# A change to a kernel

A Trainium2 kernel in Tile. Each change is traced through the code before it is run; then its result is given, and at the end why.

## The inputs

From the reference program:

~~~python
D_MODEL = 1024
BATCH = 1
SEQ = 256
DEPTH = 1
DEC_BATCH = 1
DEC_SEQ = 2048
PAST_LEN = 512
GRID_W = 64
N_HEADS = 4
HEAD_DIM = 64
V_DIM = 2 * HEAD_DIM
ATTN_WIDTH = N_HEADS * V_DIM
QK_WIDTH = N_HEADS * 2 * HEAD_DIM
N_FOUR_GROUPS = 4
FOUR_GROUP = 128
FOUR_WIDTH = N_FOUR_GROUPS * FOUR_GROUP
PROJ_WIDTH = 2 * QK_WIDTH + ATTN_WIDTH + FOUR_WIDTH
MIX_WIDTH = ATTN_WIDTH + FOUR_WIDTH
D_FF = 4 * D_MODEL
ROPE_BASE = 10000.0
ROPE_AXIS_DIM = HEAD_DIM // 2
Q_BLOCK = 128
EPS = 1e-6
kernel_name = "hybrid_diffattn_fnet_prefix_dit_step"
_drawn_inputs = setup_inputs
def setup_inputs(seed: int = 0) -> dict:
    key = jax.random.key(seed)
    ks = jax.random.split(key, 24)
    f32 = jnp.float32
    nrm = lambda k, shape, s: (jax.random.normal(k, shape, f32) * s)
    return {
        'x_prompt': nrm(ks[0], (BATCH, SEQ, D_MODEL), 1.0),
        'x_sample': nrm(ks[1], (DEC_BATCH, DEC_SEQ, D_MODEL), 1.0),
        'c': nrm(ks[2], (DEC_BATCH, D_MODEL), 1.0),
        'cache_k': nrm(ks[3], (DEC_BATCH, DEPTH, PAST_LEN, N_HEADS, 2, HEAD_DIM), 1.0),
        'cache_v': nrm(ks[4], (DEC_BATCH, DEPTH, PAST_LEN, N_HEADS, V_DIM), 1.0),
        'c_ctx': nrm(ks[5], (D_MODEL,), 1.0),
        'w_mod': nrm(ks[6], (DEPTH, D_MODEL, 6 * D_MODEL), 0.5 * D_MODEL ** -0.5),
        'b_mod': nrm(ks[7], (DEPTH, 6 * D_MODEL), 0.02),
        'norm1_g': 1.0 + nrm(ks[8], (DEPTH, D_MODEL), 0.02),
        'w_in': nrm(ks[9], (DEPTH, D_MODEL, PROJ_WIDTH), D_MODEL ** -0.5),
        'q_norm_g': 1.0 + nrm(ks[10], (DEPTH, HEAD_DIM), 0.02),
        'k_norm_g': 1.0 + nrm(ks[11], (DEPTH, HEAD_DIM), 0.02),
        'lambda_q1': nrm(ks[12], (DEPTH, HEAD_DIM), 0.1),
        'lambda_k1': nrm(ks[13], (DEPTH, HEAD_DIM), 0.1),
        'lambda_q2': nrm(ks[14], (DEPTH, HEAD_DIM), 0.1),
        'lambda_k2': nrm(ks[15], (DEPTH, HEAD_DIM), 0.1),
        'subln_g': 1.0 + nrm(ks[16], (DEPTH, V_DIM), 0.02),
        'w_four': nrm(ks[17], (DEPTH, N_FOUR_GROUPS, FOUR_GROUP, FOUR_GROUP), FOUR_GROUP ** -0.5),
        'w_out': nrm(ks[18], (DEPTH, MIX_WIDTH, D_MODEL), MIX_WIDTH ** -0.5),
        'norm2_g': 1.0 + nrm(ks[19], (DEPTH, D_MODEL), 0.02),
        'w1': nrm(ks[20], (DEPTH, D_MODEL, D_FF), D_MODEL ** -0.5),
        'w2': nrm(ks[21], (DEPTH, D_FF, D_MODEL), D_FF ** -0.5),
    }
def setup_inputs(seed=0):
    import zlib
    import numpy as np
    out = dict(_drawn_inputs(seed))
    spreads = {}
    factors = {'cache_k': 4.783,
     'cache_v': 4.024,
     'norm1_g': 3.117,
     'q_norm_g': 8.0,
     'k_norm_g': 2.759,
     'lambda_q1': 8.0,
     'lambda_k1': 3.667,
     'lambda_q2': 64.0,
     'lambda_k2': 8.0,
     'subln_g': 23.943,
     'norm2_g': 6.17}
    for name, (base, spread) in spreads.items():
        noise = np.random.default_rng([zlib.crc32(name.encode()), seed]).standard_normal(out[name].shape)
        drawn = base * np.exp(spread * noise) if base else spread * noise
        out[name] = __import__('jax').numpy.asarray(drawn.astype(out[name].dtype))
    for name, factor in factors.items():
        out[name] = (out[name] * factor).astype(out[name].dtype)
    return out
~~~

## The kernel

This version passes the check below. Parts that the changes do not touch are left out, as marked.

~~~python
import math
from contextlib import ExitStack
import numpy as np
import concourse.bass as bass
import concourse.tile as tile
from concourse import mybir
from concourse.masks import make_identity
F32 = mybir.dt.float32
F32R = mybir.dt.float32r
AF = mybir.ActivationFunctionType
ALU = mybir.AluOpType
AX = mybir.AxisListType
PSUM = bass.MemoryType.PSUM
DRAM = bass.MemoryType.DRAM
P = 128
D = 1024
KD = D // P
NP = 256
NS = 2048
NT = NP + NS
# ... lines 21 to 23 left out
EPS = 1e-6
LAM_INIT = 0.8 - 0.6 * math.exp(-0.3 * 0)
GRID_W = 64
TSTEP, TPROMPT, AVS = 5.2, 1.3, 6
FULL = (4, 14)
def f32(ap):
    return ap.bitcast(F32)
def body(tc, a, out):
    nc = tc.nc
    ctx = ExitStack()
    with ctx:
        const = ctx.enter_context(tc.tile_pool(name="const", bufs=1))
        dram = ctx.enter_context(tc.tile_pool(name="dram", bufs=1, space=DRAM))
        def cst(name, shape, dt=F32):
            return const.tile(shape, dt, tag=name, name=name)
        def scratch(name, shape):
            return dram.tile(shape, F32, tag=name, name=name)
        fp, fs = scratch("fp", [NP, 512]), scratch("fs", [NS, 512])
        vs = scratch("vs", [NS, 512])
        NK = (PAST + NS, NP)
# ... lines 44 to 50 stand in the diff
        HB = NT // 2
        hop = [[scratch(f"hd{p}_{b}", [P, 4, 384]) for b in range(3)] for p in range(8)]
        t6d = [scratch(f"t6_{k}", [P, 512]) for k in range(16)]
        sop = [[scratch(f"sd{p}_{b}", [P, 16, 384]) for b in range(3)] for p in range(8)]
        ident = cst("ident", [P, P])
        make_identity(nc, ident)
        mhalf = cst("mhalf", [P, 16])
        nc.vector.memset(mhalf, -0.5)
        ones = cst("ones", [P, 1])
        nc.vector.memset(ones, 1.0)
        modc = cst("modc", [P, 48, 2])
        scale1 = cst("scale1", [P, KD, 2])
        scale2 = cst("scale2", [P, KD, 2])
        cols = cst("cols", [P, P])
        qg, kg = cst("qg", [P, P]), cst("kg", [P, P])
        nlam = cst("nlam", [P, 1])
        def pow_mhalf(dst, src, n):
            nc.gpsimd.tensor_tensor(dst, src, mhalf[:, :n], op=ALU.pow)
        def mm3(ps, lh, ll, rh, rl, first, last):
            nc.tensor.matmul(ps, lh, rh, start=first, stop=False)
            nc.tensor.matmul(ps, lh, rl, start=False, stop=False)
            nc.tensor.matmul(ps, ll, rh, start=False, stop=last)
        def setup_small(pool, pps):
            rows = pool.tile([P, P], F32, tag="t2", name="rows", bufs=6)
# ... lines 75 to 81 left out
            e = pool.tile([16, P], F32, tag="t2", name="e", bufs=6)
# ... lines 83 to 86 left out
            pr = pps.tile([P, P], F32, tag="pg", name="pr")
# ... lines 88 to 97 left out
            lq = pool.tile([P, 4, 64], F32, tag="t2", name="lq", bufs=6)
# ... lines 99 to 106 left out
        wmod = a["w_mod"][0].rearrange("(k p) n -> p k n", p=P)
        def mod_load(pool, gi):
            w = [pool.tile([P, 2, 512], F32, tag="st4", name=f"wm{gi}_{i}") for i in range(4)]
            for i in range(4):
                nc.sync.dma_start(w[i], wmod[:, 2 * i:2 * i + 2, gi * 512:gi * 512 + 512])
            return w
# ... lines 113 to 115 left out
        def mod_group(t2, pps, gi, w):
            pr = pps.tile([P, 512], F32, tag="pg", name=f"pr{gi}")
# ... lines 118 to 121 left out
            pm = pps.tile([P, 4, 2], F32, tag="pm", name=f"pm{gi}")
# ... lines 123 to 125 left out
        def mod_group_v(t2, pps, gi, w):
            pm = pps.tile([P, 4, 2], F32, tag="pm", name=f"pm{gi}")
# ... lines 128 to 138 left out
        def mk_scale(dst, c0, gcol):
            nc.vector.tensor_scalar_add(dst, modc[:, c0:c0 + KD, :], 1.0)
            nc.vector.tensor_mul(dst, dst, cols[:, gcol:gcol + KD].unsqueeze(2).to_broadcast([P, KD, 2]))
        def mk_gate(pps, dst, c0, s, halves=(0, 1)):
            for hf in halves:
                pg = pps.tile([P, 512], F32, tag="pg", name=f"pg{c0}_{s}_{hf}", bufs=1)
                for j in range(4):
                    col = modc[:, c0 + hf * 4 + j, s:s + 1]
                    nc.tensor.matmul(pg[:, j * P:(j + 1) * P], col.to_broadcast([P, P]), ident, start=True, stop=True)
                nc.scalar.copy(dst[:, hf * 512:hf * 512 + 512], pg)
        def norm(pool, xt, nm, dst=None):
            junk = pool.tile([P, D], mybir.dt.bfloat16, tag="nsq", name=f"nsq{nm}", bufs=1)
            ss = pool.tile([P, 1], F32, tag="nss", name=f"nss{nm}")
            nc.scalar.activation(junk, xt, AF.Square, accum_out=ss)
            nc.vector.tensor_scalar(ss, ss, 1.0 / D, EPS, op0=ALU.mult, op1=ALU.add)
            rs = pool.tile([P, 1], F32, tag="nrs", name=f"nrs{nm}")
            pow_mhalf(rs, ss, 1)
            nc.vector.tensor_scalar_mul(xt if dst is None else dst, xt, rs)
        def mod_T(pool, pps, xn, scale, shift0, s, nm, bufs=1):
            hT = pool.tile([P, KD, P], F32, tag="hT", name=f"hT{nm}", bufs=bufs)
            for b in range(2):
                pt = pps.tile([P, 4, P], F32, tag="pt", name=f"pt{nm}_{b}")
                for j in range(4):
                    k = b * 4 + j
                    nc.tensor.transpose(pt[:, j, :], xn[:, k * P:(k + 1) * P], ident)
                for j in range(4):
                    k = b * 4 + j
# ... lines 166 to 182 stand in the diff
                nc.sync.dma_start(X[i], (a["x_prompt"][0][i * P:i * P + P] if i < 2 else
                                         a["x_sample"][0][i * P - NP:i * P - NP + P]))
            def transposed(i):
                s = 1 if i < 2 else 0
                hT = mod_T(p1, pp, X.pop(i), scale1, 0, s, f"a{i}")
                hh = p1.tile([P, KD, P], F32R, tag="hh", name=f"hh{i}")
                hl = p1.tile([P, KD, P], F32R, tag="hl", name=f"hl{i}")
                nc.vector.tensor_copy(hh, hT)
                nc.vector.tensor_sub(hl, hT, f32(hh))
                HH[i] = hh, hl
            def proj(i, g):
                ps = pp.tile([P, 512], F32, tag="pj", name=f"pj{i}_{g}", bufs=4)
                hh, hl = HH[i]
# ... lines 196 to 225 stand in the diff
                                             gt[:, 0:64].unsqueeze(1).to_broadcast([P, 8, 64]))
                        if m == 1:
                            nc.sync.dma_start(out[2][i * P:i * P + P], o)
                    else:
                        tb = p1.tile([P, P], F32, tag="tb", name=f"tb{i}_{m}")
                        nc.vector.tensor_mul(tb, rp, gt)
                        nc.vector.tensor_mul(o.rearrange("p (g d) -> p g d", d=64),
                                             qn.rearrange("p (g d) -> p g d", d=64),
                                             tb[:, 0:64].unsqueeze(1).to_broadcast([P, 8, 64]))
                        t = t2(f"qt{i}_{m}")
                        tv = t.rearrange("p (g x h j) -> p x g h j", x=2, h=2, j=16)
                        qv = qn.rearrange("p (g x h j) -> p x g h j", x=2, h=2, j=16)
                        bv = tb[:, 64:128].rearrange("p (x h j) -> p x h j", h=2, j=16)
                        for x in range(2):
                            nc.vector.tensor_mul(tv[:, x], qv[:, x, :, ::-1, :],
# ... lines 241 to 247 stand in the diff
                    nc.tensor.transpose(pt[:, h, :], src[:, h * P:h * P + P], ident)
                hi, lo = t2r(f"{nm}h"), t2r(f"{nm}l")
                ptf = pt.rearrange("p h t -> p (h t)")
                nc.scalar.copy(hi, ptf)
                nc.vector.tensor_sub(lo, ptf, f32(hi))
                return [f32(x).rearrange("p (h t) -> p h t", h=H) for x in (hi, lo)]
            def k_store(s, kt, hl):
                for m in range(2):
# ... lines 256 to 275 stand in the diff
            def v_post(i):
                s = 1 if i < 2 else 0
                n = i if s else i - 2
                ps = PJ.pop((i, 2))
# ... lines 280 to 350 stand in the diff
                proj(i, 1)
                qk_T(i - 1)
                squares(i, 1)
                proj(i, 2)
                qk_post(i)
                v_post(i)
                proj(i, 3)
                f_post(i)
                if i % 2 and mg < 12:
# ... lines 360 to 406 stand in the diff
                    if d is None:
                        continue
                    py = pp.tile([P, 512], F32, tag="y", name="py")
# ... lines 410 to 513 stand in the diff
                    self.s, self.h, self.nm = s, h, f"{'sp'[s]}{h}"
                    self.nk = NK[s]
                    self.nkt, self.nbk = self.nk // P, (self.nk + 511) // 512
                    self.ng = (NS, NP)[s] // 256
                    self.tok0 = (NP, 0)[s] // P
                    self.hc = slice(h * P, h * P + P)
                def load_k(self):
                    self.KS = []
                    for m in range(2):
                        t = ak.tile([P, self.nk], F32R, tag=f"KS{m}_{self.s}", name=f"KS{m}{self.nm}")
                        nc.sync.dma_start(f32(t), kd[self.s][self.h, m])
                        self.KS.append(t)
                def load_v(self):
                    s, h = self.s, self.h
                    self.V = ak.tile([P, self.nkt, 2, P], F32R, tag=f"V_{s}", name=f"V{self.nm}")
                    nc.sync.dma_start(f32(self.V), vd[s][h])
                    self.vf = {}
                    if not s:
                        for kb in FULL:
                            t = ak.tile([P, 2, P], F32, tag=f"vf{kb}", name=f"vf{kb}{self.nm}")
# ... lines 534 to 536 left out
            class Group:
# ... lines 538 to 547 left out
                def fill(self, j, m, b):
                    if m == 0 and b == 0:
                        nm = f"{self.nm}_{j}"
                        self.mx[j] = at.tile([P, 2, 8], F32, tag="mx", name=f"mx{nm}", bufs=4)
                        self.sm[j] = at.tile([P, 2, 8], F32, tag="smx", name=f"sm{nm}", bufs=4)
# ... lines 553 to 563 left out
                def exp(self, j, m, b):
# ... lines 565 to 572 left out
                    else:
                        x = int(c0 >= PCUT)
                        if (j, x) not in self.p1:
                            self.p1[j, x] = at.tile([P, min(nk, (PCUT, 2560 - PCUT)[x])], F32, tag=f"P1{x}_{self.hd.s}", name=f"P1{nm}_{x}")
                        dst = self.p1[j, x][:, c0 - x * PCUT:c0 - x * PCUT + w]
                    nc.scalar.activation(dst, S, AF.Exp, bias=self.mx[j][:, m, 6:7], accum_out=self.sm[j][:, m, b:b + 1])
                def combine(self, j):
# ... lines 580 to 584 left out
                    for x in range(2):
                        lo, hi = (0, PCUT)[x], min(nk, (PCUT, 2560)[x])
# ... lines 587 to 592 left out
                def tr(self, kb):
                    pt = pS.tile([P, 4, P], F32, tag="pt", name=f"pt{self.nm}_{kb}", bufs=2)
# ... lines 595 to 609 left out
                        self.po = pS.tile([P, 512], F32, tag="po", name=f"po{self.nm}")
# ... lines 611 to 706 left out
        NF = DFF // P // 2
        ms1 = ctx.enter_context(tc.tile_pool(name="m_s1", bufs=2, side="right"))
        w1s = a["w1"][0].rearrange("(k p) f -> p k f", p=P)
        RAW, HR = {}, {}
# ... lines 711 to 714 left out
            t = ms1.tile([P, 512], F32, tag="raw", name=nm, bufs=8)
# ... lines 716 to 730 left out
        with ExitStack() as c4:
            wp = c4.enter_context(tc.tile_pool(name="o_w", bufs=1))
            t4 = c4.enter_context(tc.tile_pool(name="o_t", bufs=2))
# ... lines 734 to 740 left out
                w = t4.tile([P, D], F32, tag="wr", name=f"wo{k}", bufs=3)
# ... lines 742 to 757 left out
                pm = pp.tile([P, 4, P], F32, tag="pm", name=f"pmx{i}", bufs=1)
# ... lines 759 to 769 left out
                po = pp.tile([P, 512], F32, tag="po", name=f"po4_{i}_{hf}", bufs=3)
# ... lines 771 to 813 left out
        ms2 = ctx.enter_context(tc.tile_pool(name="m_s2", bufs=2, side="right", reuse_waits="tile"))
        OPB, AHEAD = 9, 6
# ... lines 816 to 818 left out
        def op(nm, shared=True):
            if shared:
                return [ms2.tile([P, 512], F32R, tag=f"op{x}", name=f"op{x}{nm}", bufs=OPB) for x in "hl"]
# ... lines 822 to 851 left out
            hi, lo = (pool.tile([P, 2, 384], F32R, tag=f"s{x}", name=f"s{x}{m}", bufs=bufs) for x in "hl")
# ... lines 853 to 863 left out
        with ExitStack() as c5:
            hp = c5.enter_context(tc.tile_pool(name="m_h", bufs=1, reuse_waits="tile"))
            t5 = c5.enter_context(tc.tile_pool(name="m_t", bufs=2, reuse_waits="tile"))
            pp = c5.enter_context(tc.tile_pool(name="m_p", bufs=2, space=PSUM))
            WO, HO, PSB, U, G = {}, {}, {}, {}, {}
# ... lines 869 to 911 left out
            def squares():
                for q, nm, z in SQ:
                    g = t5.tile([P, 384], F32, tag=f"g{nm}", name=f"g{nm}_{q}")
                    nc.scalar.activation(g, z, AF.Relu)
                    nc.scalar.activation(g, g, AF.Square)
                    G[q, nm] = g
                SQ.clear()
# ... lines 919 to 1013 left out
        with ExitStack() as c6:
            wk = own["wk"] = c6.enter_context(tc.tile_pool(name="y_w", bufs=2, reuse_waits="tile"))
            t6 = own["t6"] = c6.enter_context(tc.tile_pool(name="y_t", bufs=2, reuse_waits="tile"))
            pp = c6.enter_context(tc.tile_pool(name="y_p", bufs=2, space=PSUM, reuse_waits="tile"))
# ... lines 1018 to 1057 left out
            PREP, BLOCKS = {}, {6: 1, 5: 2, 7: 2, 4: 2}
# ... lines 1059 to 1072 left out
                        ps = [pp.tile([P, 512], F32, tag="ps", name=f"ps{i}_{b}_{j}", bufs=6) for j in range(3)]
# ... lines 1074 to 1156 left out
~~~

## The check

Each version is built for the chip and then run in the instruction-level simulator with its race detector on. The run must end, and the outputs must be finite and agree with the reference within bounds. A version can fail by a data race, a semaphore race, a deadlock, NaN or inf, wrong values, a read of memory that it has not written, or a refusal by the build. The simulator fills memory that was never written with NaN and refuses most reads of bytes that still belong to an earlier tile. Tile gives a tile its slot at its first write; tiles of one tag take their slots in the order in which the code first writes them, while other ready work may be reordered; a deadlock over slots is found when the kernel is built.

## Change 1, to the kernel above

~~~diff
--- before.py
+++ after.py
@@ -44,7 +44,6 @@
         kd = [scratch(f"kd{s}", [H, 2, P, NK[s]]) for s in range(2)]
         vd = [scratch(f"vd{s}", [H, P, NK[s] // P, 2, P]) for s in range(2)]
         qd = [scratch(f"qd{s}", [H, (NS, NP)[s] // 256, P, 2, 2, 256]) for s in range(2)]
-        fr = scratch("fr", [NS, 512])
         att = [scratch(f"att{i}", [P, 512]) for i in range(NT // P)]
         four = scratch("four", [512, NT])
         xnew = [scratch(f"xnew{i}", [P, D]) for i in range(NT // P)]
@@ -166,17 +165,26 @@
                     nc.scalar.activation(hT[:, k, :], pt[:, j, :], AF.Identity,
                                          bias=modc[:, shift0 + k, s:s + 1], scale=scale[:, k, s:s + 1])
             return hT
+        perm = ExitStack()
+        pj = perm.enter_context(tc.tile_pool(name="perm", bufs=1, side="right"))
+        jm, k0, kn = (pj.tile([P, P], F32, tag=x, name=x) for x in ("jm", "k0", "kn"))
+        for t in (jm, k0, kn):
+            nc.vector.memset(t, 0.0)
+        nc.vector.tensor_copy(jm[:, 1:P], ident[:, P - 1:0:-1])
+        nc.vector.tensor_copy(k0[:, 0:1], ident[:, 0:1])
+        nc.vector.tensor_scalar_mul(kn[:, 0:1], ident[:, 0:1], -1.0)
+        right = ExitStack()
+        wr = right.enter_context(tc.tile_pool(name="p1wr", bufs=1, side="right"))
         with ExitStack() as c1:
             p1 = c1.enter_context(tc.tile_pool(name="p1", bufs=2))
             wp = c1.enter_context(tc.tile_pool(name="p1w", bufs=1))
             pp = c1.enter_context(tc.tile_pool(name="p1p", bufs=2, space=PSUM))
             pps = c1.enter_context(tc.tile_pool(name="p0p", bufs=1, space=PSUM))
-            st = c1.enter_context(tc.tile_pool(name="p0s", bufs=4))
             N1 = NT // P
             def t2(nm):
                 return p1.tile([P, 512], F32, tag="t2", name=nm, bufs=6)
             def t2r(nm):
-                return p1.tile([P, 512], F32R, tag="t2r", name=nm, bufs=6)
+                return po.tile([P, 512], F32R, tag="t2r", name=nm, bufs=6)
             X, HH, PJ, RS, QK = {}, {}, {}, {}, {}
             def load(i):
                 X[i] = p1.tile([P, D], F32, tag="x", name=f"x{i}")
@@ -196,30 +204,36 @@
                 for k in range(KD):
                     mm3(ps, hh[:, k, :], hl[:, k, :], wh[g][k], wl[g][k], k == 0, k == KD - 1)
                 PJ[i, g] = ps
-            def squares(i, m):
+            def squares(i, m, single=False):
                 if m == 0:
                     RS[i] = (p1.tile([P, 16], F32, tag="qss", name=f"qss{i}"), p1.tile([P, 16], F32, tag="qrs", name=f"qrs{i}"))
                 ss, rs = RS[i]
                 sq = t2(f"sq{i}_{m}")
                 nc.scalar.activation(sq, PJ[i, m], AF.Square)
                 nc.vector.tensor_reduce(ss[:, m * 8:m * 8 + 8], sq.rearrange("p (g d) -> p g d", d=64), axis=AX.X, op=ALU.add)
-                if m == 1:
-                    nc.vector.tensor_scalar(ss, ss, 1.0 / 64, EPS, op0=ALU.mult, op1=ALU.add)
-                    pow_mhalf(rs, ss, 16)
-            def qk_post(i):
+                c = slice(m * 8, m * 8 + 8) if single else slice(0, 16)
+                if m == 1 or single:
+                    nc.vector.tensor_scalar(ss[:, c], ss[:, c], 1.0 / 64, EPS, op0=ALU.mult, op1=ALU.add)
+                    nc.gpsimd.tensor_tensor(rs[:, c], ss[:, c], mhalf[:, c], op=ALU.pow)
+            RP = {}
+            def rope_load(i):
+                if i >= 2:
+                    RP[i] = p1.tile([P, P], F32, tag="rp", name=f"rp{i}")
+                    nc.scalar.dma_start(RP[i], a["rope"][i * P - NP:i * P - NP + P])
+            def qk_post(i, ms=(0, 1)):
                 s = i < 2
-                if not s:
-                    rp = p1.tile([P, P], F32, tag="rp", name=f"rp{i}")
-                    nc.scalar.dma_start(rp, a["rope"][i * P - NP:i * P - NP + P])
-                rs = RS.pop(i)[1]
-                res = []
-                for m in range(2):
+                if ms[0] == 0:
+                    rope_load(i)
+                rp = RP.get(i)
+                rs = RS[i][1]
+                res = QK.setdefault(i, [])
+                for m in ms:
                     gt = (qg, kg)[m]
                     qn = t2(f"qn{i}_{m}")
                     nc.vector.tensor_mul(qn.rearrange("p (g d) -> p g d", d=64),
                                          PJ.pop((i, m)).rearrange("p (g d) -> p g d", d=64),
                                          rs[:, m * 8:m * 8 + 8].unsqueeze(2).to_broadcast([P, 8, 64]))
-                    o = p1.tile([P, 512], F32, tag="qo", name=f"qo{i}_{m}", bufs=2)
+                    o = po.tile([P, 512], F32, tag="qo", name=f"qo{i}_{m}", bufs=2)
                     if s:
                         nc.vector.tensor_mul(o.rearrange("p (g d) -> p g d", d=64),
                                              qn.rearrange("p (g d) -> p g d", d=64),
@@ -241,7 +255,6 @@
                                                  bv[:, x].unsqueeze(1).to_broadcast([P, 8, 2, 16]))
                         nc.vector.tensor_add(o, o, t)
                     res.append(o)
-                QK[i] = res
             def head_T(src, nm):
                 pt = pp.tile([P, 4, P], F32, tag="pt", name=f"pt{nm}")
                 for h in range(H):
@@ -256,20 +269,25 @@
                     for x in range(2):
                         nc.sync.dma_start(kd[s][:, m, x * 64:x * 64 + 64, kt * P:kt * P + P].rearrange("h p k -> p h k"),
                                           hl[x][m * 64:m * 64 + 64])
-            def qk_T(i):
+            def k_T(i):
                 s = 1 if i < 2 else 0
-                q, k = QK.pop(i)
                 n = i if s else i - 2
-                k_store(s, n if s else 4 + n, head_T(k, f"kT{i}"))
-                hl = head_T(q, f"qT{i}")
+                k_store(s, n if s else 4 + n, head_T(QK[i][1], f"kT{i}"))
+            def q_T(i):
+                s = 1 if i < 2 else 0
+                n = i if s else i - 2
+                hl = head_T(QK[i][0], f"qT{i}")
                 for m in range(2):
                     for x in range(2):
                         for d in range(2):
                             nc.sync.dma_start(qd[s][:, n // 2, d * 64:d * 64 + 64, x, m, n % 2 * P:n % 2 * P + P]
                                               .rearrange("h p k -> p h k"), hl[x][m * 64:m * 64 + 64])
-            def v_split(s, kt, src, hi_eng, nm):
+            def qk_T(i):
+                k_T(i)
+                q_T(i)
+            def v_split(s, kt, src, nm):
                 hi, lo = t2r(f"{nm}h"), t2r(f"{nm}l")
-                (nc.scalar.copy if hi_eng else nc.vector.tensor_copy)(hi, src)
+                nc.scalar.copy(hi, src)
                 nc.vector.tensor_sub(lo, src, f32(hi))
                 for x, t in enumerate((hi, lo)):
                     nc.sync.dma_start(vd[s][:, :, kt, x, :].rearrange("h p e -> p h e"), f32(t).rearrange("p (h e) -> p h e", h=H))
@@ -280,71 +298,76 @@
                 o = t2(f"vo{i}")
                 nc.scalar.copy(o, ps)
                 nc.sync.dma_start(out[3][n * P:n * P + P] if s else vs[n * P:n * P + P], o)
-                v_split(s, n if s else 4 + n, o, 0, f"v{i}")
+                v_split(s, n if s else 4 + n, o, f"v{i}")
             def f_post(i):
                 s = 1 if i < 2 else 0
                 n = i if s else i - 2
                 o = t2(f"fo{i}")
                 nc.scalar.copy(o, PJ.pop((i, 3)))
                 nc.sync.dma_start((fp if s else fs)[n * P:n * P + P], o)
-                if not s:
-                    r0 = n * P
-                    cnt = P - 1 if r0 == 0 else P
-                    lo = 1 if r0 == 0 else r0
-                    nc.scalar.dma_start(fr[NS - r0 - P + 1:NS - lo + 1].rearrange("r (b c) -> b r c", b=4),
-                                        fs[lo:lo + cnt][::-1].rearrange("r (b c) -> b r c", b=4))
-                    if r0 == 0:
-                        nc.scalar.dma_start(fr[0:1], fs[0:1])
             def cache_tile(c):
                 o = t2(f"ck{c}")
                 nc.scalar.dma_start(o, ck[c * P:c * P + P])
                 k_store(0, c, head_T(o, f"ckT{c}"))
                 o = t2(f"cv{c}")
                 nc.scalar.dma_start(o, cv[c * P:c * P + P])
-                v_split(0, c, o, 1, f"cv{c}")
+                v_split(0, c, o, f"cv{c}")
             ck = a["cache_k"][0, 0].rearrange("t h m d -> t (h m d)")
             cv = a["cache_v"][0, 0].rearrange("t h d -> t (h d)")
             setup_small(p1, pps)
             load(0)
             load(1)
-            for gi in (0, 1, 2, 3):
-                (mod_group, mod_group_v)[gi % 2](t2, pps, gi, mod_load(st, gi))
-            norm(p1, X[0], "a0")
-            mk_scale(scale1, 8, 80)
-            wh = [[wp.tile([P, 512], F32R, tag=f"wh{g}_{k}", name=f"wh{g}_{k}") for k in range(KD)] for g in range(4)]
-            wl = [[wp.tile([P, 512], F32R, tag=f"wl{g}_{k}", name=f"wl{g}_{k}") for k in range(KD)] for g in range(4)]
+            wh, wl = ([[(wp if g == 2 else wr).tile([P, 512], F32R, tag=f"w{x}{g}_{k}", name=f"w{x}{g}_{k}") for k in range(KD)]
+                       for g in (0, 1, 2, 3)] for x in "hl")
             wsrc = a["w_in"][0].rearrange("(k p) n -> p k n", p=P)
-            transposed(0)
-            for g in range(4):
-                for kk in range(4):
-                    w = st.tile([P, 2, 512], F32, tag="st4", name=f"win{g}_{kk}")
-                    nc.sync.dma_start(w, wsrc[:, 2 * kk:2 * kk + 2, g * 512:g * 512 + 512])
-                    for j in range(2):
-                        k = kk * 2 + j
-                        nc.scalar.copy(wh[g][k], w[:, j, :])
-                        (nc.vector if k % 3 else nc.gpsimd).tensor_sub(wl[g][k], w[:, j, :], f32(wh[g][k]))
-                proj(0, g)
-                if g == 0:
-                    norm(p1, X[1], "a1")
-                    transposed(1)
-                    load(2)
-                if g < 2:
-                    squares(0, g)
-                if g == 2:
-                    qk_post(0)
-                    v_post(0)
-                if g == 3:
-                    f_post(0)
-            wm = None
-            for i in range(1, N1):
+            with tc.tile_pool(name="p0r", bufs=3, side="right") as rows:
+                def row(src, nm):
+                    w = rows.tile([P, 2048], F32, tag="row", name=nm)
+                    nc.sync.dma_start(w, src)
+                    return w
+                pr = [pp.tile([P, 512], F32, tag="pj", name=f"pr{gi}", bufs=4) for gi in range(4)]
+                for k in range(KD):
+                    w = row(wmod[:, k, 0:2048], f"wm{k}")
+                    for gi in range(4):
+                        nc.tensor.matmul(pr[gi][0:2, :], cols[:, k:k + 9:8], w[:, gi * 512:gi * 512 + 512], start=(k == 0), stop=(k == KD - 1))
+                pm = pps.tile([P, 16, 2], F32, tag="pg", name="pm16")
+                for gi in range(4):
+                    r = t2(f"mr{gi}")
+                    (nc.vector.tensor_copy if gi % 2 else nc.scalar.copy)(r[0:2, :], pr[gi][0:2, :])
+                    for j in range(4):
+                        nc.tensor.transpose(pm[:, gi * 4 + j, :], r[0:2, j * P:(j + 1) * P], ident[0:2, 0:2])
+                nc.vector.tensor_add(modc[:, 0:16, :], pm, cols[:, 32:48].unsqueeze(2).to_broadcast([P, 16, 2]))
+                mk_scale(scale1, 8, 80)
+                norm(p1, X[0], "a0")
+                transposed(0)
+                norm(p1, X[1], "a1")
+                PJ.update({(0, g): pp.tile([P, 512], F32, tag="pj", name=f"pj0_{g}", bufs=4) for g in range(4)})
+                for k in range(KD):
+                    w = row(wsrc[:, k, :], f"win{k}")
+                    for g in range(4):
+                        c = slice(g * 512, g * 512 + 512)
+                        nc.scalar.copy(wh[g][k], w[:, c])
+                        (nc.gpsimd if g == 3 else nc.vector).tensor_sub(wl[g][k], w[:, c], f32(wh[g][k]))
+                    for g in range(4):
+                        mm3(PJ[0, g], HH[0][0][:, k, :], HH[0][1][:, k, :], wh[g][k], wl[g][k], k == 0, k == KD - 1)
+                    if k == 4:
+                        transposed(1)
+                        load(2)
+            po = c1.enter_context(tc.tile_pool(name="p1o", bufs=2, reuse_waits="tile"))
+            squares(0, 0)
+            squares(0, 1)
+            qk_post(0)
+            v_post(0)
+            f_post(0)
+            wm, LAST = None, N1 - 1
+            for i in range(1, LAST):
                 mg = 3 + (i + 1) // 2
                 if i % 2 and mg < 12:
-                    wm = mod_load(st, mg)
+                    wm = mod_load(po, mg)
                 if i + 1 < N1:
                     norm(p1, X[i + 1], f"a{i + 1}")
                 proj(i, 0)
-                if i + 1 < N1:
-                    transposed(i + 1)
+                transposed(i + 1)
                 if i + 2 < N1:
                     load(i + 2)
                 squares(i, 0)
@@ -360,47 +383,84 @@
                     mod_group_v(t2, pps, mg, wm)
                 if i in (4, 6, 8, 10):
                     cache_tile((i - 4) // 2)
-            qk_T(N1 - 1)
             mk_scale(scale2, 32, 88)
-        with ExitStack() as c2:
-            fw = c2.enter_context(tc.tile_pool(name="f_w", bufs=1))
-            ft = c2.enter_context(tc.tile_pool(name="f_t", bufs=2))
-            pp = c2.enter_context(tc.tile_pool(name="f_p", bufs=2, space=PSUM))
-            def pair(tag, nm, bufs, w=512):
-                return [ft.tile([P, 512], F32R, tag=tag, name=f"{nm}{x}", bufs=bufs)[:, :w] for x in "hl"]
-            def split(src, nm):
-                hi, lo = pair("src", nm, 20)
-                nc.scalar.copy(hi, src)
-                nc.vector.tensor_sub(lo, src, f32(hi))
-                return hi, lo
-            def load_dft(nm, n, w):
-                res = []
-                for t in range(n // P):
-                    m = ft.tile([P, 512], F32, tag="dft", name=f"{nm}{t}", bufs=3)
-                    nc.scalar.dma_start(m[:, :w], a[nm][t * P:t * P + P])
-                    hi, lo = pair("mat", f"{nm}{t}", 20, w)
+            V = nc.vector
+            with tc.manual_schedule():
+                proj(LAST, 3)
+                qk_T(LAST - 1)
+                f_post(LAST)
+                proj(LAST, 0)
+                squares(LAST, 0, True)
+                proj(LAST, 1)
+                squares(LAST, 1, True)
+                right.close()
+                fa = right.enter_context(tc.tile_pool(name="f_a", bufs=2, side="right", reuse_waits="tile"))
+                def ft32(pool, tag, nm, bufs):
+                    return pool.tile([P, 512], F32, tag=tag, name=nm, bufs=bufs)
+                def split(src, nm, pool, tag, bufs):
+                    hi, lo = (pool.tile([P, 512], F32R, tag=tag, name=f"{nm}{x}", bufs=bufs) for x in "hl")
+                    nc.scalar.copy(hi, src)
+                    V.tensor_sub(lo, src, f32(hi))
+                    return hi, lo
+                def dft(nm, t, w, pool, tag, bufs, raw, nraw, rpool=None):
+                    m = ft32(rpool or pool, raw, f"{nm}{t}", nraw)
+                    nc.sync.dma_start(m[:, :w], a[nm][t * P:t * P + P])
+                    hi, lo = (pool.tile([P, w], F32R, tag=tag, name=f"{nm}{t}{x}", bufs=bufs) for x in "hl")
                     nc.scalar.copy(hi, m[:, :w])
                     nc.gpsimd.tensor_sub(lo, m[:, :w], f32(hi))
-                    res.append((hi, lo))
-                return res
-            c128 = fw.tile([P, P], F32, tag="c128", name="c128")
-            s128 = fw.tile([P, P], F32, tag="s128", name="s128")
-            nc.scalar.dma_start(c128, a["c128"])
-            nc.scalar.dma_start(s128, a["s128"])
+                    return hi, lo
+                FA, FB, DS, SS = {}, {}, {}, {}
+                def f_load(t):
+                    FA[t] = ft32(fa, "fa", f"fa{t}", 8)
+                    nc.sync.dma_start(FA[t], fs[t * P:t * P + P])
+                    FB[t] = ft32(fa, "fb", f"fb{t}", 4)
+                    nc.sync.dma_start(FB[t], fs[t * P + 1024:t * P + 1152])
+                def f_fold(t):
+                    SS[t] = ft32(fa, "ss", f"ss{t}", 8)
+                    V.tensor_add(SS[t], FA[t], FB[t])
+                    V.tensor_sub(FA[t], FA[t], FB[t])
+                    DS[t] = FA[t]
+                def rev(d, T, t, pool, tag, **kw):
+                    ps = pool.tile([P, 512], F32, tag=tag, name=f"rev{T}_{t}", **kw)
+                    nc.tensor.matmul(ps, jm, d[2 * T - 1 - t], start=True, stop=False)
+                    nc.tensor.matmul(ps, kn if t == 0 else k0, d[(2 * T - t) % (2 * T)], start=False, stop=True)
+                    return ps
+                def even_odd(d, T, t, ps, e, o):
+                    V.tensor_sub(e, d[t], ps)
+                    V.tensor_add(o, d[t], ps)
+                    if t == 0:
+                        V.tensor_copy(o[0:1, :], d[T][0:1, :])
+                co, so = [], []
+                for t in range(4):
+                    f_load(t)
+                    f_fold(t)
+                proj(LAST, 2)
+                qk_post(LAST, (0,))
+                for t in range(4, 8):
+                    f_load(t)
+                    f_fold(t)
+                    if t == 5:
+                        v_post(LAST)
+                for t in range(4):
+                    co.append(dft("c2048", t, 512, fa, "mat", 16, "fb", 4))
+                qk_post(LAST, (1,))
+                q_T(LAST)
+                def src_pair(d, T, t, ps):
+                    e, o = (ft32(fa, "fb", f"{x}{T}_{t}", 4) for x in "eo")
+                    even_odd(d, T, t, ps, e, o)
+                    return e, o
+                E, O, LATE = {}, {}, {}
+                for t in range(2):
+                    e, o = src_pair(DS, 4, t, rev(DS, 4, t, pp, "pt"))
+                    E[t] = split(e, f"E{t}", fa, "src", 12)
+                    O[t] = split(o, f"O{t}", fa, "src", 12)
+                k_T(LAST)
+        with ExitStack() as c2:
+            fw = c2.enter_context(tc.tile_pool(name="f_w", bufs=1, reuse_waits="tile"))
+            ft = c2.enter_context(tc.tile_pool(name="f_t", bufs=2, reuse_waits="tile"))
+            pp = c2.enter_context(tc.tile_pool(name="f_p", bufs=2, space=PSUM, reuse_waits="tile"))
+            ys = [fw.tile([P, NS], F32, tag=f"ys{g}", name=f"ys{g}") for g in range(4)]
             cw = []
-            for g in range(4):
-                w = ft.tile([P, P], F32, tag="wf", name=f"wf{g}")
-                nc.scalar.dma_start(w, a["w_four"][0, g])
-                pw = pp.tile([P, 512], F32, tag="mx", name=f"pw{g}")
-                nc.tensor.matmul(pw[:, 0:P], c128, w, start=True, stop=True)
-                nc.tensor.matmul(pw[:, P:2 * P], s128, w, start=True, stop=True)
-                r = fw.tile([P, 3, P], F32R, tag=f"cwh{g}", name=f"cwh{g}")
-                l = fw.tile([P, 3, P], F32R, tag=f"cwl{g}", name=f"cwl{g}")
-                nc.scalar.copy(r[:, 0:2, :], pw[:, 0:2 * P].rearrange("p (t c) -> p t c", t=2))
-                nc.vector.tensor_sub(l[:, 0:2, :], pw[:, 0:2 * P].rearrange("p (t c) -> p t c", t=2), f32(r[:, 0:2, :]))
-                nc.vector.tensor_scalar_mul(r[:, 2, :], f32(r[:, 1, :]), -1.0)
-                nc.vector.tensor_scalar_mul(l[:, 2, :], f32(l[:, 1, :]), -1.0)
-                cw.append((r, l))
             def yT(dst, g, A, B, w, mirror_dst=None):
                 r, l = cw[g]
                 for d, si in ((dst, 2), (mirror_dst, 1)):
@@ -410,104 +470,131 @@
                     mm3(py[:, :w], r[:, 0, :], l[:, 0, :], A[0][:, :w], A[1][:, :w], True, False)
                     mm3(py[:, :w], r[:, si, :], l[:, si, :], B[0][:, :w], B[1][:, :w], False, True)
                     nc.scalar.copy(d, py[:, :w])
-            def ab(g, src, mats, w, nm):
-                res = []
-                for q in range(len(src)):
-                    pa = pp.tile([P, 512], F32, tag="ab", name=f"pab{nm}{g}_{q}")
-                    n = len(src[q])
-                    for t in range(n):
-                        mm3(pa[:, :w], src[q][t][0][:, g * P:g * P + P], src[q][t][1][:, g * P:g * P + P],
-                            mats[q][t][0], mats[q][t][1], t == 0, t == n - 1)
-                    hi = ft.tile([P, 512], F32R, tag=f"abh{q}", name=f"abh{nm}{g}_{q}")
-                    lo = ft.tile([P, 512], F32R, tag=f"abl{q}", name=f"abl{nm}{g}_{q}")
-                    nc.scalar.copy(hi[:, :w], pa[:, :w])
-                    nc.vector.tensor_sub(lo[:, :w], pa[:, :w], f32(hi[:, :w]))
-                    res.append((hi, lo))
-                return res
-            V = nc.vector
-            def tmp(nm):
-                return ft.tile([P, 512], F32, tag="tmp", name=nm, bufs=5)
-            c256, s256 = load_dft("c256", 256, 256), load_dft("s256", 256, 256)
-            src = []
-            for t in range(2):
-                f = tmp(f"fpt{t}")
-                nc.sync.dma_start(f, fp[t * P:t * P + P])
-                src.append(split(f, f"fpt{t}"))
-            for g in range(4):
-                A, B = ab(g, (src, src), (c256, s256), 256, "p")
+            def pab(nm):
+                return pp.tile([P, 512], F32, tag="ab", name=f"pab{nm}", bufs=5)
+            def ab_mm(pa, g, src, mat, w, first, last):
+                mm3(pa[:, :w], src[0][:, g * P:g * P + P], src[1][:, g * P:g * P + P], mat[0], mat[1], first, last)
+            def evac(pa, q, w, nm):
+                hi = ft.tile([P, 512], F32R, tag=f"abh{q}", name=f"abh{nm}", bufs=4 - 2 * q)
+                lo = ft.tile([P, 512], F32R, tag=f"abl{q}", name=f"abl{nm}", bufs=4 - 2 * q)
+                nc.scalar.copy(hi[:, :w], pa[:, :w])
+                V.tensor_sub(lo[:, :w], pa[:, :w], f32(hi[:, :w]))
+                return hi, lo
+            def ab(g, q, src, mats, w, nm):
+                pa = pab(f"{nm}{g}_{q}")
+                n = len(src)
+                for t in range(n):
+                    ab_mm(pa, g, src[t], mats[t], w, t == 0, t == n - 1)
+                return evac(pa, q, w, f"{nm}{g}_{q}")
+            def put_odd(g, A, B):
+                yo = ys[g].rearrange("p (j t) -> p j t", t=2)
+                yT(yo[:, 0:512, 1], g, A, B, 512, yo[:, 1023:511:-1, 1])
+            def put_prompt(g, A, B):
                 y = ft.tile([P, NP], F32, tag="yp", name=f"yp{g}")
                 yT(y, g, A, B, 256)
-                nc.sync.dma_start(four[g * P:g * P + P, 0:NP], y)
-            def ld(row, nm, rev=False):
-                f = ft.tile([P, 512], F32, tag="ld", name=f"{nm}_{row}_{int(rev)}", bufs=10)
-                nc.sync.dma_start(f, fr[NS - row:NS - row + P] if rev else fs[row:row + P])
-                return f
-            def ld1(r):
-                x = ft.tile([1, 512], F32, tag="sm", name=f"sm{r}", bufs=4)
-                nc.sync.dma_start(x, fs[r:r + 1])
-                return x
-            ys = [fw.tile([P, NS], F32, tag=f"ys{g}", name=f"ys{g}") for g in range(4)]
-            co, so = load_dft("c2048", 512, 512), load_dft("s2048", 512, 512)
-            E, O = [], []
-            for t in range(4):
-                x0, x2 = ld(t * P, "n0"), ld(t * P + 1024, "n2")
-                r1, r2 = ld(1024 - t * P, "r1", True), ld(2048 - t * P, "r2", True)
-                V.tensor_sub(x0, x0, x2)
-                V.tensor_sub(r1, r1, r2)
-                e, o = tmp(f"e{t}"), tmp(f"o{t}")
-                V.tensor_sub(e, x0, r1)
-                V.tensor_add(o, x0, r1)
-                if t == 0:
-                    u, v = ld1(512), ld1(1536)
-                    V.tensor_sub(o[0:1, :], u, v)
-                E.append(split(e, f"E{t}"))
-                O.append(split(o, f"O{t}"))
-            for g in range(4):
-                A, B = ab(g, (E, O), (co, so), 512, "o")
-                yo = ys[g].rearrange("p (j t) -> p j t", t=2)
-                yT(yo[:, 0:512, 1], g, A, B, 512, yo[:, 1023:511:-1, 1])
-            c2, s2 = load_dft("c1024", 256, 256), load_dft("s1024", 256, 256)
-            E, O = [], []
-            for t in range(2):
-                x0, x1, x2, x3 = (ld(t * P + 512 * j, f"q{j}") for j in range(4))
-                r1, r2, r3, r4 = (ld(r - t * P, f"s{r}", True) for r in (1024, 2048, 512, 1536))
-                V.tensor_add(x0, x0, x2)
-                V.tensor_add(x1, x1, x3)
-                V.tensor_sub(x0, x0, x1)
-                V.tensor_add(r3, r3, r4)
-                V.tensor_add(r1, r1, r2)
-                V.tensor_sub(r3, r3, r1)
-                e, o = tmp(f"e2{t}"), tmp(f"o2{t}")
-                V.tensor_sub(e, x0, r3)
-                V.tensor_add(o, x0, r3)
-                if t == 0:
-                    u, v, w_, z = (ld1(r) for r in (256, 1280, 768, 1792))
-                    V.tensor_add(u, u, v)
-                    V.tensor_add(w_, w_, z)
-                    V.tensor_sub(o[0:1, :], u, w_)
-                E.append(split(e, f"E2{t}"))
-                O.append(split(o, f"O2{t}"))
-            for g in range(4):
-                A, B = ab(g, (E, O), (c2, s2), 256, "e")
+                nc.scalar.dma_start(four[g * P:g * P + P, 0:NP], y)
+            def put_even(g, A, B):
                 ye = ys[g].rearrange("p (j t) -> p j t", t=4)
                 yT(ye[:, 0:256, 2], g, A, B, 256, ye[:, 511:255:-1, 2])
-            c3, s3 = load_dft("c512", 512, 512), load_dft("s512", 512, 512)
-            S2 = []
-            for t in range(4):
-                x0, x1, x2, x3 = (ld(t * P + 512 * j, f"u{j}") for j in range(4))
-                V.tensor_add(x0, x0, x2)
-                V.tensor_add(x1, x1, x3)
-                V.tensor_add(x0, x0, x1)
-                S2.append(split(x0, f"S2{t}"))
-            for g in range(4):
-                A, B = ab(g, (S2, S2), (c3, s3), 512, "f")
+            def put_four(g, A, B):
                 ye = ys[g].rearrange("p (j t) -> p j t", t=4)
                 yT(ye[:, :, 0], g, A, B, 512)
-                nc.sync.dma_start(four[g * P:g * P + P, NP:NT], ys[g])
+                nc.scalar.dma_start(four[g * P:g * P + P, NP:NT], ys[g])
+            cp, sp, c2m, s2m, c3, s3, sp_, E2, O2, S2, D2 = [], [], [], [], [], [], [], {}, {}, {}, {}
+            def d_prompt(t):
+                cp.append(dft("c256", t, 256, ft, "mat2", 16, "fb", 4, fa))
+                sp.append(dft("s256", t, 256, ft, "mat2", 16, "fb", 4, fa))
+            def s_prompt(t):
+                f = ft32(fa, "fb", f"fpt{t}", 4)
+                nc.sync.dma_start(f, fp[t * P:t * P + P])
+                sp_.append(split(f, f"fpt{t}", ft, "src2", 8))
+            def fold2(t):
+                D2[t] = ft32(fa, "fa", f"d2_{t}", 8)
+                V.tensor_sub(D2[t], SS[t], SS[t + 4])
+                V.tensor_add(SS[t], SS[t], SS[t + 4])
+            def d_even(t):
+                c2m.append(dft("c1024", t, 256, ft, "mat2", 16, "fb", 4, fa))
+                s2m.append(dft("s1024", t, 256, ft, "mat2", 16, "fb", 4, fa))
+            def s_even(t):
+                e, o = src_pair(D2, 2, t, rev(D2, 2, t, pp, "y"))
+                E2[t] = split(e, f"E2{t}", ft, "src2", 8)
+                O2[t] = split(o, f"O2{t}", ft, "src2", 8)
+            def d_four(m, nm, t):
+                m.append(dft(nm, t, 512, fa, "mat", 16, "fb", 4))
+            def s_four(t):
+                S2[t] = split(SS[t], f"S2{t}", fa, "src", 12)
+            PREP = ([(d_prompt, t) for t in range(2)] + [(s_prompt, t) for t in range(2)] + [(fold2, t) for t in range(4)] +
+                    [(d_even, t) for t in range(2)] + [(s_even, t) for t in range(2)] +
+                    [(d_four, c3, "c512", t) for t in range(4)] + [(s_four, t) for t in range(4)] +
+                    [(d_four, s3, "s512", t) for t in range(4)])
+            def prep(n):
+                for _ in range(min(n, len(PREP))):
+                    fn, *args = PREP.pop(0)
+                    fn(*args)
+            with tc.manual_schedule():
+                c128 = fw.tile([P, P], F32, tag="c128", name="c128")
+                s128 = fw.tile([P, P], F32, tag="s128", name="s128")
+                wf = fw.tile([P, 4, P], F32, tag="wf", name="wf")
+                nc.sync.dma_start(c128, a["c128"])
+                nc.sync.dma_start(s128, a["s128"])
+                nc.sync.dma_start(wf, a["w_four"][0].rearrange("g p c -> p g c"))
+                for t in (2, 3):
+                    e, o = src_pair(DS, 4, t, rev(DS, 4, t, pp, "y"))
+                    E[t] = split(e, f"E{t}", fa, "src", 12)
+                    LATE[t] = o
+                    if t == 2:
+                        so.append(dft("s2048", 0, 512, fa, "mat", 16, "fb", 4))
+                paE = [pab(f"E{g}") for g in range(4)]
+                for t in range(4):
+                    for g in range(4):
+                        ab_mm(paE[g], g, E[t], co[t], 512, t == 0, t == 3)
+                    if t == 0:
+                        O[2] = split(LATE[2], "O2_", fa, "src", 12)
+                        so.append(dft("s2048", 1, 512, fa, "mat", 16, "fb", 4))
+                    if t == 1:
+                        so.append(dft("s2048", 2, 512, fa, "mat", 16, "fb", 4))
+                    if t == 2:
+                        so.append(dft("s2048", 3, 512, fa, "mat", 16, "fb", 4))
+                A = [evac(paE[0], 0, 512, "E0")]
+                pw = [pp.tile([P, 512], F32, tag="mx", name=f"pw{g}", bufs=1) for g in range(2)]
+                for h in range(2):
+                    for j in range(2):
+                        nc.tensor.matmul(pw[h][:, j * 256:j * 256 + P], c128, wf[:, 2 * h + j, :], start=True, stop=True)
+                        nc.tensor.matmul(pw[h][:, j * 256 + P:j * 256 + 256], s128, wf[:, 2 * h + j, :], start=True, stop=True)
+                    r = fw.tile([P, 2, 3, P], F32R, tag=f"cwh{h}", name=f"cwh{h}")
+                    l = fw.tile([P, 2, 3, P], F32R, tag=f"cwl{h}", name=f"cwl{h}")
+                    pv = pw[h].rearrange("p (g t c) -> p g t c", g=2, t=2)
+                    nc.scalar.copy(r[:, :, 0:2, :], pv)
+                    V.tensor_sub(l[:, :, 0:2, :], pv, f32(r[:, :, 0:2, :]))
+                    V.tensor_scalar_mul(r[:, :, 2, :], f32(r[:, :, 1, :]), -1.0)
+                    V.tensor_scalar_mul(l[:, :, 2, :], f32(l[:, :, 1, :]), -1.0)
+                    cw += [(r[:, j], l[:, j]) for j in range(2)]
+                A += [evac(paE[g], 0, 512, f"E{g}") for g in range(1, 4)]
+                O[3] = split(LATE[3], "O3_", fa, "src", 12)
+                pend = None
+                for g in range(4):
+                    B = ab(g, 1, [O[t] for t in range(4)], so, 512, "o")
+                    if pend:
+                        put_odd(*pend)
+                    pend = g, A[g], B
+                    prep(3)
+                for src, mats, w, nm, put in ((lambda: (sp_, sp_), (cp, sp), 256, "p", put_prompt),
+                                              (lambda: ([E2[t] for t in range(2)], [O2[t] for t in range(2)]), (c2m, s2m), 256, "e", put_even),
+                                              (lambda: ([S2[t] for t in range(4)],) * 2, (c3, s3), 512, "f", put_four)):
+                    for g in range(4):
+                        x = src()
+                        nA = ab(g, 0, x[0], mats[0], w, nm)
+                        nB = ab(g, 1, x[1], mats[1], w, nm)
+                        (last_put if nm != "p" or g else put_odd)(*pend)
+                        last_put, pend = put, (g, nA, nB)
+                        prep(2)
+                last_put(*pend)
+            right.close()
+            perm.close()
         with ExitStack() as c3_:
-            ak = c3_.enter_context(tc.tile_pool(name="a_k", bufs=2))
-            at = c3_.enter_context(tc.tile_pool(name="a_t", bufs=2))
-            pS = c3_.enter_context(tc.tile_pool(name="a_ps", bufs=1, space=PSUM))
+            ak = c3_.enter_context(tc.tile_pool(name="a_k", bufs=2, side="right", reuse_waits="tile"))
+            at = c3_.enter_context(tc.tile_pool(name="a_t", bufs=2, reuse_waits="tile"))
+            pS = c3_.enter_context(tc.tile_pool(name="a_ps", bufs=1, space=PSUM, reuse_waits="tile"))
             PCUT = 1024
             class Head:
                 def __init__(self, s, h):
~~~

### Trace

1. Hunks in order.
- DRAM `fr` removed.
- New right-side pools: `perm` (`jm`, `k0`, `kn`) and `wr` (weight groups 0, 1, 3). Pool `st` goes; `t2r`, `qo` and `st4` move to `po`.
- `squares` and `qk_post` can run one half at a time; `rope_load` is split out.
- `qk_T` is split into `k_T` and `q_T`; `v_split` copies on ScalarE; the `fr` DMAs leave `f_post`.
- Startup: row loads of 2048 columns, four `pj` banks for modulation and then for tile 0. The main loop stops at 16, with `mod_load(po, mg)`.
- The last tile sits in `manual_schedule`, with `fa` placed where `wr` was.
- Fourier phase: folds, `rev` matmuls, `PREP` queue, tags `fa`, `fb`, `ss`, `mat`, `src`, `mat2`, `src2`, `ab`, `mx`, `y`.
- Attention pools: right side for `ak`, and `reuse_waits`.

2. Removal of `fr`: does any read remain? `ld` and the `f_post` DMA used it, and both are gone. The reversal becomes `jm[:, 1:P] = ident[:, P-1:0:-1]`, so jm[p,c]=1 where p=128-c. For T=4, output row m≥1 is `d[7-t]` row 128-m, index 1024-128t-m, as the old reversed load had. Row 0 comes from `d[(8-t)%8]` row 0 through `k0`, or minus `d[0]` through `kn` at t=0. The old value there was fs[1024]-fs[0], the same. Row 0 of `o` becomes `d[4]` row 0 = fs[512]-fs[1536], the old `u - v`. T=2 over D2 agrees too: D2[2] row 0 is x256+x1280-(x768+x1792). Values hold.

3. Startup PSUM: `pj` 4 + `pt` 2 + `pg` 1 + `pm` 1 = 8 banks. The four `pr` groups each own a bank, so interleaved `start` flags do not clear one another; the Trainium skill's PSUM page gives the zero region as one bank by the written quadrants. `cols[:, k:k+9:8]` picks columns k and k+8, a [128,2] stationary operand. The layout of `cols` is in left-out lines.

4. Startup names: `PJ[0,g]` is written after the `pr` copies; `HH[0]` exists from `transposed(0)`; `load(2)` takes x0's slot after `transposed(0)` has read it. `t2r` needs `po`, which is opened before `v_post(0)`, its first user. All defined in time.

5. `mod_load(po, mg)`: four `st4` tiles with two buffers, where there were four. w[2]'s load needs w[0] read by `mod_group_v`. In the ordinary scheduled loop that load can be held while other work proceeds, if w[0]'s last reader does not itself need w[2]. Those reader lines are left out, so this stays unsettled and carries no verdict.

6. Main loop end: i runs 1..16, mg 4..11 at odd i up to 15. `transposed(17)` happens at i=16. `qk_T(15)` happens at i=16, then `qk_T(LAST-1)` = 16 in the new region, then `q_T(17)` and `k_T(17)`. `single=True` normalises columns 0:8, then 8:16. For tile 17 the `pj` slots are g=3 (freed by `f_post`), 0, 1, 2: four suffice.

7. `right.close()` before `proj(LAST, 2)`: do its weights vanish? `(wp if g == 2 else wr)` keeps group 2 on the left. Groups 0, 1 and 3 have had their last matmuls issued, and `fa` was opened with `reuse_waits="tile"`. `fa` totals 8+4+8+16+12 = 48 tiles of 2 KiB = 98304 bytes, exactly `wr`'s 48.

8. Space in the Fourier phase, bytes per partition. `fw`: 32768 + 512 + 512 + 2048 + 12288 = 48128. `ft`: mat2 16384, src2 16384, abh0/abl0 16384, abh1/abl1 8192, yp 2048 = 59392. Right: 98304 + 1536 = 99840. Constants about 2688. Sum 210048 against about 208 KiB. It fits, with under 3 KiB over.

9. Slots under `manual_schedule`. `fb` (4): LATE[2] and LATE[3] live with `s2048_0`; `O[2]` is split before `s2048_1`. Enough. `src` (12): E0, O0, E1, O1, E2, E3 fill 12; `O[2]` comes after E[0]'s matmuls at t=0, and `O[3]` after all of E. `s_four` comes in the prompt loop, after all B matmuls. `mat` (16): co 8 + so 8, then c3 over co and s3 over so, in order. `fa` (8): D2 replaces DS blocks already read. PSUM: ab 5 + mx 1 + y 2 = 8.

10. `src2`, `bufs=8`: each `split` makes two tiles. `s_prompt(0)` and `s_prompt(1)` make 4. `s_even(0)` makes E2[0] and O2[0]: 4 more, 8 in all. `s_even(1)` wants 4 more, so are any of the eight released before it?

11. `PREP` positions: d_prompt 0-1, s_prompt 2-3, fold2 4-7, d_even 8-9, s_even 10-11. `prep(3)` runs after B in each of four trips:
- g=0: 0, 1, 2
- g=1: 3, 4, 5
- g=2: 6, 7, 8
- g=3: 9, 10, 11

So `s_even(1)` is written in trip g=3. The readers of `sp_` are `ab(g, 0, x[0], ...)` and `ab(g, 1, x[1], ...)` of the "p" loop, all later. E2[0] and O2[0] are read later still, in the "e" loop. No `src2` tile has been released when E2[1]'s `nc.scalar.copy(hi, src)` needs the ninth slot.

12. Could engines run ahead and free `sp_`? With the written order kept per engine, ScalarE stops at that copy. PE may start the prompt `ab` groups, but each needs one of five `ab` banks, emptied by `evac`'s `nc.scalar.copy(hi[:, :w], pa[:, :w])`, which is queued behind the stopped copy. Releasing `sp_` takes 8 groups, through g=3 B. Five banks cannot hold 8, and the `y` banks also wait on ScalarE. The copy waits for matmuls that wait for evacuations behind the copy: a cycle. Only free reordering of the region would escape it, by delaying `s_even(1)` past the "p" loop; the name `manual_schedule` and its hand-interleaved order point to order being kept, though its rule is not printed.

13. Remaining places: `last_put` is evaluated only after its first assignment, since the first trip takes `put_odd`. abh0 holds four A's, and A[0] is released by `put_odd` of trip g=1. abh1 holds two B's. `right.close()` and `perm.close()` pop in stack order before `ak` opens on the right.

14. Weighing: numerics, PSUM and space hold on the printed lines. `st4` with two buffers is a possible second stall. The strongest fault is `src2`: 12 tiles live against 8 slots in an order-keeping region, certain on any schedule that keeps that order and found at the build. The forecast is a deadlock over slots.

Verdict before the run: it deadlocks (chance of passing: 22 in 100).

### Result

The version deadlocked.

~~~text
DeadlockException: Deadlock detected!
Tile E21h_5042 (needed by I-5044, InstTensorCopy from kernel.py::402) is waiting for a slot of tag 'src2' of pool 'f_t' (bufs=8); all of that tag's slots are held by E20h_5027, E20l_5028, O20h_5031, O20l_5032, fpt0h_4874, fpt0l_4875, fpt1h_4913, fpt1l_4914.
Tile c5122_5132 (needed by I-5133, InstDMACopy from kernel.py::407) is waiting for a slot of tag 'fb' of pool 'f_a' (bufs=4); all of that tag's slots are held by c5120_5088, c5121_5094, e2_1_5038, o2_1_5039.
If the tiles on a line above must be live at the same time, raise bufs= for their tag or give some of them another tag.
  line 1239, in kernel: with tile.TileContext(nc, schedule_with_timeline_sim=True) as tc:
~~~

## Trying a fix

Steps 10 to 12 found this. The first line is their ninth slot: `E21h` against the four `fpt` and four E2/O2 tiles of `src2`. The `fb` line follows: `e2_1` and `o2_1` await splits. `s_even(1)` can follow the last `sp_` matmul and must precede the "e" loop.

~~~diff
--- before.py
+++ after.py
@@ -525,6 +525,6 @@
                 S2[t] = split(SS[t], f"S2{t}", fa, "src", 12)
             PREP = ([(d_prompt, t) for t in range(2)] + [(s_prompt, t) for t in range(2)] + [(fold2, t) for t in range(4)] +
-                    [(d_even, t) for t in range(2)] + [(s_even, t) for t in range(2)] +
-                    [(d_four, c3, "c512", t) for t in range(4)] + [(s_four, t) for t in range(4)] +
+                    [(d_even, t) for t in range(2)] + [(s_even, 0)] +
+                    [(d_four, c3, "c512", t) for t in range(4)] + [(s_four, t) for t in range(4)] + [(s_even, 1)] +
                     [(d_four, s3, "s512", t) for t in range(4)])
             def prep(n):
~~~

`s_even(1)` becomes entry 19, taken in the last "p" trip after `nB`, so the four `fpt` tiles have had every reader written, and E2 and O2 are complete before "e". Entry 11 is now `c512` tile 0, which takes `mat` slots of the finished `co`; `s_four` still follows the odd matmuls. No space is added. Races, attention pools and left-out lines remain the risk; the printed slot counts favour passing. Chance of passing: 68 in 100.

The patched version passed the check.

The run confirms the forecast for the simulator; the patched version was not run on a chip. The patch cures the fault for the check: `src2` keeps eight slots, and the four `fpt` tiles have had their last readers written before `s_even(1)`. It gives up preparing E2[1] and O2[1] beside the odd groups; they now follow the last prompt `nB`. `s_even(0)` stays put.

## Why change 1 failed

Where each engine keeps the written order, the first write of a tile that finds every slot of its tag held waits for a release, and the readers that give that release must not need work written behind the waiting write. That a tile gets its slot at its first write is stated with the check; that the region keeps its order is borne out by the stop.

Before the change the prompt sources were written and consumed ahead of the next splits, and `pair("src", nm, 20)` gave the tag twenty slots.

On a chip. The build stops while the instructions are being ordered, so no program exists and nothing reaches a chip.

The trace in hindsight. The forecast was right. Steps 10 to 12 decided it, and they hold. Recounted: 24 `PREP` entries, 48 `fa` tiles, and 210048 bytes in step 8 all hold. Step 12 rested on a guess that `manual_schedule` keeps the written order; the stop agrees with it. Step 5 rested on left-out lines: the patched version keeps the two `st4` buffers and passes, so `st4` stops no build. Step 3 left the layout of `cols` to left-out lines, and the passing outputs agree with it. The `fb` line of the message was not foreseen; it reads as a consequence.

To carry over. When a change queues preparation work ahead of its consumers in an order-keeping region, count the tiles of each tag first written before the first release, and check whether that release needs an engine already stopped on the tag.
